# A change to a kernel

A Trainium2 kernel in raw Bass. Each change is traced through the code before it is run; then its result is given, and at the end why.

## The inputs

From the reference program:

~~~python
D_MODEL = 1024
BATCH = 1
SEQ = 256
DEPTH = 2
DEC_BATCH = 8
DEC_SEQ = 1
PAST_LEN = 1024
PAGE_SIZE = 128
PLE_DIM = 256
SSD_EXPAND = 2
SSD_D_INNER = SSD_EXPAND * D_MODEL
SSD_HEADDIM = 64
SSD_HEADS = SSD_D_INNER // SSD_HEADDIM
SSD_GROUPS = 4
SSD_HPG = SSD_HEADS // SSD_GROUPS
SSD_STATE = 128
SSD_CONV = 4
SSD_CHUNK = 128
SSD_CONV_DIM = SSD_D_INNER + 2 * SSD_GROUPS * SSD_STATE
SSD_IN_DIM = SSD_D_INNER + SSD_CONV_DIM + SSD_HEADS
NSA_HEADS = 16
NSA_KV_HEADS = 4
NSA_REP = NSA_HEADS // NSA_KV_HEADS
NSA_HEAD_DIM = D_MODEL // NSA_HEADS
NSA_BLOCK = 64
NSA_TOP_BLOCKS = 16
NSA_WINDOW = 512
NSA_QBLK = 16
NSA_KV_SLOTS = 4
NSA_IN_DIM = NSA_HEADS * NSA_HEAD_DIM + 6 * NSA_KV_HEADS * NSA_HEAD_DIM + 3 * NSA_HEADS
N_EXPERTS = 16
N_EXPERT_GROUPS = 4
EXPERTS_PER_GROUP = N_EXPERTS // N_EXPERT_GROUPS
MOE_TOP_K = 2
D_FF_EXPERT = 512
N_SSD_LAYERS = (DEPTH + 1) // 2
N_NSA_LAYERS = DEPTH // 2
DEEPNORM_ALPHA = (2.0 * DEPTH) ** 0.25
LN_EPS = 1e-5
~~~

The reference program's inputs, by name, type and shape:

~~~text
x_prompt: float32 [1, 256, 1024]
x_sample: float32 [8, 1, 1024]
state_ssm: float32 [1, 8, 32, 64, 128]
state_conv: float32 [1, 8, 3, 3072]
cache_kv: float32 [1, 80, 128, 4, 4, 64]
cache_win: float32 [1, 8, 512, 2, 4, 64]
page_table: int32 [8, 8]
p_prompt: float32 [2, 1, 256, 256]
p_sample: float32 [2, 8, 1, 256]
ssd_w_in: float32 [1, 1024, 5152]
ssd_conv_w: float32 [1, 4, 3072]
ssd_conv_b: float32 [1, 3072]
ssd_dt_bias: float32 [1, 32]
ssd_a_log: float32 [1, 32]
ssd_d: float32 [1, 32]
ssd_norm_g: float32 [1, 2048]
ssd_w_out: float32 [1, 2048, 1024]
nsa_w_in: float32 [1, 1024, 2608]
nsa_pos_w: float32 [1, 2, 64, 4]
nsa_w_out: float32 [1, 1024, 1024]
ln1_g: float32 [2, 1024]
ln1_b: float32 [2, 1024]
ln2_g: float32 [2, 1024]
ln2_b: float32 [2, 1024]
router_w: float32 [1024, 16]
router_bias: float32 [16]
moe_w_gate: float32 [2, 16, 1024, 512]
moe_w_up: float32 [2, 16, 1024, 512]
moe_w_down: float32 [2, 16, 512, 1024]
ple_proj: float32 [2, 256, 1024]
ple_gate: float32 [2, 1024, 1024]
~~~

## The kernel

This version passes the check below. Parts that the changes do not touch are left out, as marked.

~~~python
from contextlib import ExitStack
import numpy as np
import concourse.bass as bass
from concourse import mybir
F32 = mybir.dt.float32
I32 = mybir.dt.int32
ALU = mybir.AluOpType
ACT = mybir.ActivationFunctionType
AX = mybir.AxisListType
P = 128
D = 1024
KD = D // P
SEQ = 256
DB = 8
T = SEQ + DB
QT = SEQ // P
DI, HD, NH, NG, NS, NCONV = 2048, 64, 32, 4, 128, 4
# ... lines 18 to 20 left out
AH, AKV, REP, BLK, WIN, PAST, PAGE = 16, 4, 4, 64, 512, 1024, 128
NPG = PAST // PAGE
NBP = PAST // BLK
# ... lines 24 to 26 left out
CH = 4096
# ... lines 28 to 37 left out
def trunk(nc, I, O):
    root = ExitStack()
    with root:
        def sem(name):
            return root.enter_context(nc.semaphore(name))
        def keep(name, shape, dt=F32):
            return root.enter_context(nc.sbuf_tensor(name, shape, dt))
# ... lines 45 to 47 left out
        xT = keep("xT", [P, KD, T])
# ... lines 49 to 62 left out
        dve_step, act_step, pool_step = (Chain(sem(n)) for n in ("dve_step", "act_step", "pool_step"))
        ld_const, ld_u = sem("ld_const"), [sem(f"ld_unit{n}") for n in range(8)]
        ld_chunk = [sem("ld_chunk0"), sem("ld_chunk1")]
# ... lines 66 to 68 left out
        chunk = [ring[:, 1, c * CH:(c + 1) * CH] for c in range(3)]
        def load_chunk(sp, c, src):
            sp.dma_start(chunk[c][:, 0:src.shape[1]], src).then_inc(ld_chunk[c], 16)
# ... lines 72 to 76 left out
        def load_unit(sp, L, n, dst, part=slice(0, CH)):
# ... lines 78 to 86 left out
        ld_cmp, c_used = [sem(f"ld_cmp{n}") for n in range(3)], sem("c_used")
        cmp_slot = lambda b: (b + 2) % 3
# ... lines 89 to 91 left out
        def load_cmp(sp, b, page):
            for n in range(NPG):
                sp.dma_start(cmp_buffer(b)[:, n], I["cmp_pages"][bass.ds(page[b * NPG + n], 1)].rearrange("a p c t -> (a p) c t")).then_inc(ld_cmp[cmp_slot(b)], 16)
        def cmp_multiply(eng, b, a):
            x = cmp_buffer(b)[:, :, a, :].rearrange("p n (c l) -> p n c l", l=BLK)
            return eng.tensor_tensor(x, x, wb[:, a:a + 1, :].unsqueeze(1).to_broadcast([P, NPG, 2, BLK]), ALU.mult)
# ... lines 98 to 118 left out
        with ExitStack() as ssd:
            def sb(name, shape, dt=F32):
                return ssd.enter_context(nc.sbuf_tensor(name, shape, dt))
# ... lines 122 to 125 left out
            na = sb("neg_a", [NH, 1])
# ... lines 127 to 167 left out
            pt = [ssd.enter_context(nc.psum_tensor(f"ss{i}", [P, 512], F32)) for i in range(8)]
# ... lines 169 to 199 left out
            with nc.Block() as block:
                @block.sync
                def _(sp):
# ... lines 203 to 220 left out
                    sp.dma_start(xT[:, 0, :], x_src[:, 0, :]).then_inc(ld_x, 16)
                    sp.dma_start(xT[:, 1:4, :], x_src[:, 1:4, :]).then_inc(ld_x1, 16)
                    sp.dma_start(wk[0][:, 512:2048], I["ssd_w_in"][wk_src[0]][:, 512:2048]).then_inc(ld_half, 16)
                    sp.dma_start(xT[:, 4:8, :], x_src[:, 4:8, :]).then_inc(ld_x2, 16)
# ... lines 225 to 343 left out
                def _(act):
# ... lines 345 to 367 left out
                    def root(g):
# ... lines 369 to 375 left out
                    A(na[:], heads[:, 1:2], ACT.Exp).then_inc(tile_taken, 1)
# ... lines 377 to 447 left out
                def _(pe):
                    tr, mm = nc.tensor.transpose, nc.tensor.matmul
                    tri = m384[:, 0:P]
                    def conv_tile(m, ks=range(KD)):
# ... lines 452 to 456 left out
                        wc = wk[s].rearrange("p (k n) -> p k n", k=KD)
# ... lines 458 to 461 left out
                    def z_tile(j):
# ... lines 463 to 467 left out
                        wc = wk[c % 3].rearrange("p (k n) -> p k n", k=KD)
                        for k in range(KD):
                            last = mm(z_bank[:, 0:T], wc[:, k, (j % 4) * P:(j % 4 + 1) * P], xT[:, k, :], start=k == 0, stop=k == KD - 1)
# ... lines 471 to 478 left out
                    def cumulate():
# ... lines 480 to 488 left out
                        mm(aux[0:2 * NH, SEQ:2 * SEQ], both[0], m384[:, 0:SEQ], start=True, stop=False, skip_group_check=True)
                        mm(aux[0:2 * NH, SEQ + P:2 * SEQ], both[1], tri, start=False, stop=True, skip_group_check=True).then_inc(cum_pe, 1)
# ... lines 491 to 525 left out
                    def y_pair(j):
# ... lines 527 to 530 left out
                        for s in range(2):
                            h, half = 2 * j + s, 64 * s
                            mm(yb[half:half + 64, 0:SEQ], xd[:, 0, h * HD:(h + 1) * HD], mm_[:, h % 4, 0:SEQ], start=True, stop=False, skip_group_check=True)
                        for s in range(2):
                            h, half = 2 * j + s, 64 * s
                            mm(yb[half:half + 64, P:SEQ], xd[:, 1, h * HD:(h + 1) * HD], mm_[:, h % 4, SEQ:3 * P], start=False, stop=True,
                               skip_group_check=True).then_inc(y_done, 1)
# ... lines 538 to 581 left out
                    for k in range(KD):
                        last = mm(pt[0][0:NH, 0:T], wdt[:, k, :], xT[:, k, :], start=k == 0, stop=k == KD - 1)
# ... lines 584 to 645 left out
                def _(dve):
# ... lines 647 to 707 left out
                    V.tensor_scalar(na[:], na[:], -1.0, None, ALU.mult)
# ... lines 709 to 712 left out
                    V.tensor_scalar(dta, dt[:], na[:, 0:1], None, ALU.mult).then_inc(dt_ready, 1)
# ... lines 714 to 799 left out
                    for m in range(KD):
                        dve.wait_ge(o_done, d0 + m + 1)
                        V.scalar_tensor_tensor(xT[:, m, :], xT[:, m, :], ALPHA, o_bank[m][:, 0:T], ALU.mult, ALU.add).then_inc(o_taken, 1)
        nc.clear_and_free_semaphores(ssd_sems)
        class Norm:
            def __init__(self, L, which):
                self.use = 2 * L + which
# ... lines 807 to 813 stand in the diff
            gathered, packed, gu_half, gu_done, silu_ok, hid_ok, turned, ht_ok, down_done, ys_ok, sc_done, acc_ok = moe_sems
            tile3 = [(0, P), (P, P), (SEQ, DB)]
            NF, NP2 = FF // P, NE // 2
            n1, n2, n8 = NP2 * L, 2 * NP2 * L, 8 * NP2 * L
            with ExitStack() as st:
                def sb(name, shape, dt=F32):
                    return st.enter_context(nc.sbuf_tensor(f"{name}{L}", shape, dt))
# ... lines 821 to 829 left out
                xg = sb("x_packed", [P, KD, 2 * CAP])
# ... lines 831 to 835 left out
                route = sb("token_and_gates", [P, 3, 1 + NE])
                sel1 = sb("slot_onehot", [P, 3, NE * CAP])
                idxf, idxi, gcol = sb("slot_token", [P, NP2]), sb("slot_token_int", [P, NP2], I32), sb("slot_gate", [P, NP2])
                xtok = [xrow[:, 0, :], xrow[:, 1, :], ys[:]]
                over = xrow[:].rearrange("p a b -> p (a b)")
                osg, ohu, gox = over[:, 0:T], over[:, T:2 * T], over[0:NE, 2 * T:3 * T]
                ohid = over[:, 3 * T:(3 + NF) * T].rearrange("p (f t) -> p f t", f=NF)
                rs, sgm = sgt[:, 0:2, :], sgt[:, 2:4, :]
                gb = [st.enter_context(nc.psum_tensor(f"mg{L}{n}", [P, 512], F32)) for n in range(2)]
                hb = [st.enter_context(nc.psum_tensor(f"mh{L}{n}", [P, 512], F32)) for n in range(2)]
                ob = [st.enter_context(nc.psum_tensor(f"mo{L}{n}", [P, 512], F32)) for n in range(4)]
                scaled = sel1[:].rearrange("p q s -> p (q s)")[:, 0:(KD + 1) * (T + 2)].rearrange("p (k t) -> p k t", k=KD + 1)
                log_ev = sg[:, 0:T]
                gate_ev = xg[:].rearrange("p k c -> p (k c)")[:, 0:2 * (T + 2)].rearrange("p (a t) -> p a t", a=2)
                gate_bank = [ob[2], ob[3], ob[0], gb[0], ob[1], gb[1]]
                s_mean, s_cent, s_sq, s_var, s_sqrt, s_rs, s_gc, s_out = ln_sems
                ln_a, ln_b = Norm(L, 0), Norm(L, 1)
                ua = ln_a.use
# ... lines 854 to 859 left out
                xtr_bank = [gb[0], ob[0], ob[1], gb[1], gb[0], ob[0]]
                sc_bank = [ob[2], ob[3], ob[1], hb[0], hb[1], ob[1], hb[0], hb[1]]
                last_bank = [gb[0], gb[1], ob[0], ob[1], hb[0], gb[0], gb[1], ob[0]]
                p_bank = [ob[2 + n % 2] for n in range(KD)]
                o_ld, o_dve, o_pe, o_act = over_sems[L]
                NPE, NDV = 1 + NF + KD, 1 + 2 * NF + KD
                def overflow(eng, body, first=None, last=None):
                    n = eng.value_load(most[0:1, 0:1], min_val=0, max_val=T)
                    with eng.If(n > CAP):
# ... lines 869 to 874 left out
                with nc.Block() as block:
                    @block.sync
                    def _(sp):
# ... lines 878 to 891 left out
                        if L == 0:
                            page = [page_number(sp, n) for n in range(2 * NPG)]
# ... lines 894 to 911 left out
                        if out is not None:
                            for m in range(0, KD, 2):
                                sp.wait_ge(e_out, KD * L + m + 2)
                                store(sp, out[:, m:m + 2, :], xT[:, m:m + 2, :])
                    @block.tensor
                    def _(pe):
# ... lines 918 to 927 left out
                        mm(gb[0][:, 0:T], ones[:], tile_sum, start=True, stop=False)
                        mm(gb[0][:, 0:T], ones[:], xT[:, KD - 1, :], start=False, stop=True).then_inc(s_mean, 1)
                        for k in range(KD):
                            last = mm(ob[3][:, 0:NE], ln_a.b[:, k:k + 1].to_broadcast([P, P]), rw[:, k, :], start=k == 0, stop=k == KD - 1)
                        last.then_inc(a_small, 1)
                        for k in range(KD):
                            pe.wait_ge(s_sq, KD * ua + k + 1)
                            last = mm(gb[1][:, 0:T], ones[:], acc[:, k, :], start=k == 0, stop=k == KD - 1)
                        last.then_inc(s_var, 1)
                        pe.wait_ge(s_gc, KD * (ua + 1))
                        for k in range(KD):
                            c = slice(32 * (k % 4), 32 * (k % 4) + 32)
                            last = mm(hb[0][c, 0:T], rwg[:, k, :], xT[:, k, :], start=k < 4, stop=k >= 4, skip_group_check=True)
                        last.then_inc(r_log, 1)
                        pe.wait_ge(s_sqrt, ua + 1)
                        for q, (t0, n) in enumerate(tile3):
                            last = tr(ob[2][0:n, q:q + 1], rs[0:1, 1, t0:t0 + n], ident[0:1, 0:1])
                        last.then_inc(a_small, 1)
                        pe.wait_ge(r_evac, L + 1)
                        for q, (t0, n) in enumerate(tile3):
                            last = mm(hb[1][0:n, q * NE:(q + 1) * NE], log_ev[:, t0:t0 + n], fold[:, 0:NE], start=True, stop=True)
                        last.then_inc(r_turn, 1)
                        def turn_x(c):
# ... lines 951 to 953 left out
                            for a in range(4):
                                last = tr(xtr_bank[c][0:n, a * P:(a + 1) * P], xT[:, 4 * (c % 2) + a, t0:t0 + n], ident[:])
# ... lines 956 to 962 left out
                        for q, (t0, n) in enumerate(tile3):
                            for p in range(q):
                                mm(hb[0][0:n, q * NE:(q + 1) * NE], ones[:, 0:n], insel[:, p, :], start=p == 0, stop=False)
                            last = mm(hb[0][0:n, q * NE:(q + 1) * NE], tri[0:n, 0:n], insel[0:n, q, :], start=q == 0, stop=True)
                        last.then_inc(r_rank, 1)
                        project(2)
                        def slot_token(i, q, bank, at):
                            n = tile3[q][1]
                            return mm(bank[:, at:at + 1 + NE], sel1[0:n, q, i * P:(i + 1) * P], route[0:n, q, :], start=q == 0, stop=q == 2)
                        pe.wait_ge(r_gate, 2 * L + 2)
                        pe.wait_ge(r_xtok, 6 * L + 6)
                        for i in range(2):
                            pe.wait_ge(r_slots, 6 * L + 2 * i + 2)
                            for q in range(3):
                                last = slot_token(i, q, ob[i], 0)
                            last.then_inc(r_idx, 1)
                            project(3 + i)
                        for q, (t0, n) in enumerate(tile3):
                            last = mm(hb[1][:, 0:NE], ones[0:n, :], insel[0:n, q, :], start=q == 0, stop=q == 2)
                        last.then_inc(r_rank, 1)
                        project(5)
                        def gates_over():
                            pe.wait_ge(e_pre, KD * (L + 1))
                            pe.wait_ge(r_over, 2 * L + 1)
                            for q, (t0, n) in enumerate(tile3):
                                last = tr(ob[2][0:NE, t0:t0 + n], gover[0:n, q, :], ident[0:n, 0:n])
                            last.then_inc(r_got, 1)
                        def turn_rows(i):
                            pe.wait_ge(row[i % 2], 16 * (4 * L + i // 2 + 1))
                            for a in range(2):
                                for k in range(4):
                                    last = tr(gb[a][:, k * P:(k + 1) * P], xrow[:, i % 2, (4 * a + k) * P:(4 * a + k + 1) * P], ident[:])
# ... lines 995 to 997 left out
                        def gate(i):
# ... lines 999 to 1006 left out
                            for k in range(KD):
                                if k % 4 == 0:
                                    pe.wait_ge(packed, n2 + 2 * i + k // 4 + 1)
                                for s in range(2):
                                    last = mm(hb[0][s * CAP:(s + 1) * CAP, :], xg[:, k, s * CAP:(s + 1) * CAP],
# ... lines 1012 to 1015 left out
                        def up(i):
# ... lines 1017 to 1020 left out
                            for k in range(KD):
                                if i < NP2 - 2 and k == KD - 2:
# ... lines 1023 to 1026 left out
                                    slot_token(i + 2, 0, ob[1], T)
                                for s in range(2):
                                    last = mm(hb[1][s * CAP:(s + 1) * CAP, :], xg[:, k, s * CAP:(s + 1) * CAP],
                                              unit(6 * i + 2 + s)[:, k * FF:(k + 1) * FF], start=k == 0, stop=k == KD - 1)
                            last.then_inc(gu_done, 1)
                        def turn(i):
                            pe.wait_ge(hid_ok, n1 + i + 1)
                            for f in range(NF):
                                last = tr(ob[0][:, f * P:(f + 1) * P], hid[:, f * P:(f + 1) * P], ident[:])
                            last.then_inc(turned, 1)
                        def down(i):
# ... lines 1038 to 1042 left out
                            for a in range(2):
                                if i >= 1:
                                    pe.wait_ge(acc_ok, n8 + 8 * (i - 1) + 1 + a)
                                for k in range(NF):
                                    for s in range(2):
                                        o = k * D + a * 512
                                        last = mm(ob[2 + a][s * CAP:(s + 1) * CAP, :], ht[:, k, s * CAP:(s + 1) * CAP], unit(6 * i + 4 + s)[:, o:o + 512],
                                                  start=k == 0, stop=k == NF - 1)
                                last.then_inc(down_done, 1)
                        def scatter(i, d0=0, d1=KD):
                            pe.wait_ge(r_tok, 15 * L + max(3, 2 * i + 1))
                            for d in range(d0, d1):
                                pe.wait_ge(ys_ok, n2 + 2 * i + (1 + d // 4 if i == NP2 - 1 else 2))
                                if i == NP2 - 1:
                                    bank = last_bank[d]
                                    pe.wait_ge(acc_ok, n8 + 8 * i + d - 4 if d >= 5 else n8 + 8 * (i - 1) + (7 if d == 4 else 6))
                                else:
                                    bank = sc_bank[d]
                                    if d >= 5:
                                        pe.wait_ge(acc_ok, n8 + 8 * i + d - 2)
                                mm(bank[:, 0:T], ys[:, d * P:(d + 1) * P], sgt[:, i, :], start=True, stop=True).then_inc(sc_done, 1)
# ... lines 1064 to 1066 left out
                        for i in range(NP2):
# ... lines 1068 to 1071 left out
                            if i < NP2 - 2:
                                slot_token(i + 2, 1, ob[1], T)
                                slot_token(i + 2, 2, ob[1], T).then_inc(r_idx, 1)
# ... lines 1075 to 1084 left out
                        def over_experts(e):
                            pe.wait_ge(o_dve, NDV * e + 2)
                            mm(gb[0][:, 0:T], ones[0:NE, :], gox, start=True, stop=True).then_inc(o_pe, 1)
                            pe.wait_ge(o_ld, 48 * e + 48)
                            for f in range(NF):
                                if f >= 1:
                                    pe.wait_ge(o_dve, NDV * e + 2 + 2 * f)
                                for w in range(2):
                                    wt = ring[:, 1, w * CH:(w + 1) * CH].rearrange("p (k n) -> p k n", k=KD)
                                    for k in range(KD):
                                        last = mm(hb[w][:, 0:T], wt[:, k, f * P:(f + 1) * P], xT[:, k, :], start=k == 0, stop=k == KD - 1)
                                last.then_inc(o_pe, 1)
                            wt = ring[:, 1, 2 * CH:3 * CH].rearrange("p (k n) -> p k n", k=NF)
                            for d in range(KD):
                                pe.wait_ge(o_dve, NDV * e + 2 + 2 * NF + d)
                                for k in range(NF):
                                    last = mm(ob[0][:, 0:T], wt[:, k, d * P:(d + 1) * P], ohid[:, k, :], start=k == 0, stop=k == NF - 1)
# ... lines 1102 to 1106 left out
                        for m in range(KD):
# ... lines 1108 to 1110 left out
                            if m >= 6:
                                pe.wait_ge(e_evac, KD * L + m - 5)
                            wc = unit(n).rearrange("p (k n) -> p k n", k=KD)
                            for k in range(KD):
                                if m == 0:
                                    ln_b.scaled_ready(pe, k)
                                last = mm(gate_bank[m % 6][:, 0:T + 2], wc[:, k, (m % 4) * P:(m % 4 + 1) * P], scaled[:, k, :], start=k == 0, stop=k == KD - 1)
                            last.then_inc(e_done, 1)
                            if m == 0:
                                pe.wait_ge(ln_total, L + 1)
                                mm(hb[0][:, 0:T], ones[:], rs[:, 0, :], start=True, stop=True).then_inc(s_mean, 1)
# ... lines 1122 to 1127 stand in the diff
                        def take_projected(m):
                            act.wait_ge(e_proj, KD * L + m + 1)
                            A_(ple[:, m, :], p_bank[m][:, 0:T], ACT.Copy).then_inc(e_pre, 1)
                        for k in range(KD):
                            act.wait_ge(s_cent, KD * ua + k + 1)
                            A_(acc[:, k, :], xT[:, k, :], ACT.Square, scale=1.0 / 32).then_inc(s_sq, 1)
                        act.wait_ge(s_var, ua + 1)
                        A_(rs[:, 1, :], gb[1][:, 0:T], ACT.Sqrt, bias=epst[:, 0:1]).then_inc(s_sqrt, 1)
# ... lines 1136 to 1147 left out
                        def pack(i):
                            for a in range(2):
# ... lines 1150 to 1152 left out
                                for k in range(4 * a, 4 * a + 4):
                                    last = A_(xg[:, k, :], gb[a][:, (k % 4) * P:(k % 4 + 1) * P], ACT.Identity, scale=ln_a.g[:, k:k + 1], bias=ln_a.b[:, k:k + 1])
                                last.then_inc(packed, 1)
                        def take_y(i, a):
# ... lines 1157 to 1163 left out
                            A_(ys[:, a * 512:(a + 1) * 512], ob[2 + a][:], ACT.Copy).then_inc(ys_ok, 1)
# ... lines 1165 to 1167 left out
                        for k in range(KD):
                            act.wait_ge(s_rs, KD * ua + k + 1)
                            A_(xT[:, k, :], xT[:, k, :], ACT.Identity, scale=ln_a.g[:, k:k + 1], bias=ln_a.b[:, k:k + 1]).then_inc(s_out, 1)
                        for i in range(NP2):
# ... lines 1172 to 1174 left out
                            A_(sg[:], hb[0][:], ACT.Silu).then_inc(silu_ok, 1)
                            if i == 0:
                                act.wait_ge(r_got, L + 1)
                                A_(gto[:], ob[2][0:NE, 0:T], ACT.Copy)
# ... lines 1179 to 1181 left out
                            A_(ht[:].rearrange("p f c -> p (f c)"), ob[0][:], ACT.Copy).then_inc(ht_ok, 1)
# ... lines 1183 to 1187 left out
                        def over_silu(e):
                            for f in range(NF):
                                act.wait_ge(o_pe, NPE * e + f + 2)
                                A_(osg, hb[0][:, 0:T], ACT.Silu).then_inc(o_act, 1)
# ... lines 1192 to 1196 left out
                        for k in range(KD):
                            act.wait_ge(s_cent, KD * ln_b.use + k + 1)
                            A_(xT[:, k, :], acc[:, k, :], ACT.Square).then_inc(s_sq, 1)
                        act.wait_ge(s_var, ln_b.use + 1)
                        A_(rs[:, 1, :], hb[1][:, 0:T], ACT.Sqrt, scale=1.0 / D, bias=epst[:, 0:1]).then_inc(s_sqrt, 1)
                        A_(sg[0:1, FF - 1:FF], epst[0:1, 0:1], ACT.Sigmoid)
                        for m in range(KD):
                            act.wait_ge(e_evac, KD * L + m + 1)
                            if m >= 2:
                                act.wait_ge(e_out, KD * L + m - 1)
# ... lines 1207 to 1210 left out
                    def _(pool):
                        for i in range(NP2):
# ... lines 1213 to 1219 left out
                            if i == 1:
                                pool.wait_ge(r_xtr, 6 * L + 6)
                                pool.wait_ge(ln_inv, 2 * L + 1)
                                for k in range(KD):
                                    nc.gpsimd.tensor_tensor(xT[:, k, :], xT[:, k, :], rs[:, 1, :], ALU.mult).then_inc(s_rs, 1)
# ... lines 1225 to 1232 left out
                        for k in range(1, KD):
                            pool.wait_ge(s_sq, KD * ln_b.use + k + 1)
                            a = xT[:, 0, :] if k == 1 else rs[:, 1, :]
                            if k < KD - 1:
                                pool_step(pool, G.tensor_tensor(rs[:, 1, :], a, xT[:, k, :], ALU.add))
                            else:
                                G.tensor_tensor(rs[:, 1, :], a, xT[:, k, :], ALU.add).then_inc(ln_squares, 1)
# ... lines 1240 to 1243 left out
                    def _(dve):
                        V = nc.vector
                        V.memset(logit, 0.0)
                        V.tensor_scalar(route[:, :, 0:1], tokid[:].unsqueeze(2), -EMPTY, None, ALU.add)
# ... lines 1248 to 1251 left out
                        dve_step(dve, V.tensor_scalar(rs[:, 0, :], gb[0][:, 0:T], 1.0 / D, None, ALU.mult))
                        for k in range(KD):
                            V.tensor_tensor(xT[:, k, :], xT[:, k, :], rs[:, 0, :], ALU.subtract).then_inc(s_cent, 1)
                        dve.wait_ge(a_small, 2 * L + 1)
                        V.tensor_copy(bias_row, ob[3][:, 0:NE]).then_inc(a_taken, 1)
                        dve.wait_ge(r_log, L + 1)
                        V.tensor_copy(log_ev, hb[0][:, 0:T]).then_inc(r_evac, 1)
                        dve.wait_ge(a_small, 2 * L + 2)
                        V.reciprocal(rtok[0:DB, 2:3], ob[2][0:DB, 2:3])
                        dve_step(dve, V.reciprocal(rtok[:, 0:2], ob[2][:, 0:2]))
                        dve.wait_ge(r_turn, L + 1)
                        for q, (t0, n) in enumerate(tile3):
                            last = V.scalar_tensor_tensor(logit[0:n, q, :], hb[1][0:n, q * NE:(q + 1) * NE], rtok[0:n, q:q + 1], bias_row[0:n, :], ALU.mult, ALU.add)
# ... lines 1265 to 1296 left out
                        for q0, q1, n in ((0, 2, P), (2, 3, DB)):
                            pk = hb[0][0:n, q0 * NE:q1 * NE].rearrange("p (q e) -> p q e", e=NE)
                            i1 = V.tensor_tensor(slot[0:n, q0:q1, :], pk, insel[0:n, q0:q1, :], ALU.mult)
                        dve_step(dve, i1)
                        def onehot(e0, e1):
                            for q0, q1, n in ((0, 2, P), (2, 3, DB)):
                                V.tensor_tensor(sel1[0:n, q0:q1, e0 * CAP:e1 * CAP].rearrange("p q (e c) -> p q e c", c=CAP),
                                                slot[0:n, q0:q1, e0:e1].unsqueeze(3).to_broadcast([n, q1 - q0, e1 - e0, CAP]),
                                                iota64[0:n, :].unsqueeze(1).unsqueeze(1).to_broadcast([n, q1 - q0, e1 - e0, CAP]), ALU.is_equal).then_inc(r_slots, 1)
                        def slot_gates(i, n, bank, at):
                            at0 = bank[:, at:at + 17 * n].rearrange("p (i c) -> p i c", c=17)[:, :, 0]
                            V.tensor_scalar(idxi[:, i:i + n], at0, EMPTY, None, ALU.add).then_inc(r_tok, 1)
                            V.tensor_scalar(idxf[:, i:i + n], at0, EMPTY, None, ALU.add)
                            for h in range(2):
                                r = slice(64 * h, 64 * h + 64)
                                i1 = V.tensor_copy(gcol[r, i:i + n], bank[r, at + 1 + 2 * i:at + 1 + 2 * i + 19 * n].rearrange("p (i c) -> p i c", c=19)[:, :, h])
                            dve_step(dve, i1)
# ... lines 1314 to 1317 left out
                        for q0, q1, n in ((0, 2, P), (2, 3, DB)):
                            pk = hb[0][0:n, q0 * NE:q1 * NE].rearrange("p (q e) -> p q e", e=NE)
                            i1 = V.tensor_scalar(gover[0:n, q0:q1, :], pk, CAP + 0.5, None, ALU.is_gt)
                        dve_step(dve, i1)
# ... lines 1322 to 1324 left out
                        for i in range(2):
                            dve.wait_ge(r_idx, 8 * L + i + 1)
                            slot_gates(i, 1, ob[i], 0)
                        V.reciprocal(rs[:, 1, :], rs[:, 1, :]).then_inc(ln_inv, 1)
                        dve.wait_ge(r_rank, 2 * L + 2)
                        dve_step(dve, V.tensor_reduce(cmax[:], hb[1][0:1, 0:NE], AX.X, ALU.max))
# ... lines 1331 to 1335 left out
                        dve_step(dve, V.tensor_scalar(acc[:], xT[:], ALPHA, None, ALU.mult))
                        def add(i, d0=0, d1=KD):
                            for d in range(d0, d1):
                                bank = last_bank[d] if i == NP2 - 1 else sc_bank[d]
# ... lines 1340 to 1342 left out
                                V.tensor_tensor(acc[:, d, :], acc[:, d, :], bank[:, 0:T], ALU.add).then_inc(acc_ok, 1)
                        for i in range(NP2):
# ... lines 1345 to 1348 left out
                            V.tensor_tensor(hid[:], hb[1][:], sg[:], ALU.mult).then_inc(hid_ok, 1)
                            if i >= 1:
                                add(i - 1, 0, 5 if i == NP2 - 1 else KD)
                            if i < NP2 - 2:
                                dve.wait_ge(r_idx, 8 * L + i + 3)
                                slot_gates(i + 2, 1, ob[1], T)
# ... lines 1355 to 1357 left out
                        def over_add(e):
                            dve.wait_ge(o_dve, NDV * e + 1)
                            V.tensor_scalar(gox, gto[:], ident[0:NE, bass.ds(e, 1)], None, ALU.mult).then_inc(o_dve, 1)
                            for f in range(NF):
                                dve.wait_ge(o_act, NF * e + f + 1)
                                V.tensor_tensor(ohu, hb[1][:, 0:T], osg, ALU.mult).then_inc(o_dve, 1)
                                dve.wait_ge(o_dve, NDV * e + 3 + 2 * f)
                                V.tensor_tensor(ohid[:, f, :], gb[0][:, 0:T], ohu, ALU.mult).then_inc(o_dve, 1)
                            for d in range(KD):
                                dve.wait_ge(o_pe, NPE * e + NF + d + 2)
                                V.tensor_tensor(acc[:, d, :], acc[:, d, :], ob[0][:, 0:T], ALU.add).then_inc(o_dve, 1)
# ... lines 1369 to 1374 left out
                        add(NP2 - 2, 5, KD)
                        add(NP2 - 1)
                        dve.wait_ge(s_mean, ln_b.use + 1)
                        dve_step(dve, V.tensor_scalar(rs[:, 0, :], hb[0][:, 0:T], 1.0 / D, None, ALU.mult))
# ... lines 1379 to 1389 stand in the diff
                        dve_step(dve, V.tensor_tensor(rs[:, 0, :], rs[:, 0, :], scaled[:, KD, 0:T], ALU.mult))
                        def finish(m):
                            dve.wait_ge(e_sig, KD * L + m + 1)
                            dve_step(dve, V.tensor_tensor(sgm[:, m % 2, :], sgm[:, m % 2, :], ple[:, m, :], ALU.mult))
                            dve.wait_ge(s_out, KD * ln_b.use + m + 1)
                            V.tensor_tensor(xT[:, m, :], sgm[:, m % 2, :], acc[:, m, :], ALU.add).then_inc(e_out, 1)
                        for m in range(KD):
                            dve.wait_ge(e_done, KD * L + m + 1)
                            if m >= 2:
                                dve.wait_ge(e_sig, KD * L + m - 1)
                            ev = gate_ev[:, m % 2, :]
                            dve_step(dve, V.tensor_tensor(ev, gate_bank[m % 6][:, 0:T + 2], scaled[:, KD, :], ALU.mult))
# ... lines 1402 to 1407 stand in the diff
            def sb(name, shape, dt=F32):
                return nsa.enter_context(nc.sbuf_tensor(name, shape, dt))
            qT = ring_b[:, 0:KD * T].rearrange("p (k t) -> p k t", k=KD)
            kvT = ring_c[:, 0:KVT * T].rearrange("p (k t) -> p k t", k=KVT)
# ... lines 1412 to 1436 left out
            nmx, sums, rcp, ex_ = sb("d_negmax", [P, 3]), sb("d_sum", [P, 3]), sb("d_rcp", [P, 3]), sb("excluded", [P, 2])
            pnd = sb("p_new_diag", [P, 2, DB])
            ptd = sb("d_probs_T", [P, 12, P])
            k18 = sb("d_small_keys", [P, 2, DB, 2 + NBP])
            pcd, pnt = sb("d_pcmp_T", [NBP, P]), sb("d_pnew_T", [DB, 2, P])
            ctmp = ss[:, 0:4 * SEQ].rearrange("p (a t) -> p a t", a=4)
            qbd = chunk[2][:, 0:2 * DB * 144].rearrange("p (a c) -> p a c", a=2)
            od = chunk[2][:, 2 * DB * 144:2 * DB * 144 + 512]
            pb = [nsa.enter_context(nc.psum_tensor(f"na{i}", [P, 512], F32)) for i in range(8)]
            pt, dp = pb[0:6], pb[6:8]
            kv_buf = [ring[:, 0, n * CH:(n + 1) * CH] for n in range(3)] + chunk[0:2]
            KV_SLOT = (1, 2, 0, 3, 4, 1, 2, 0, 3, 4, 1, 2)
            kv_dmas = lambda j: 4 if j in (4, 5, 8, 11) else 16
            kv_landed = lambda j: sum(16 * kv_dmas(m) for m in range(j + 1) if KV_SLOT[m] == KV_SLOT[j])
            tile_done, tile_taken, d0, t0 = proj_done, proj_taken, JC + 1 + KD, 2 * JC + 1 + KD
            o_done, o_taken = proj_done, proj_taken
            od0, ot0 = (n + JC + 2 * KD + KVT + 2 for n in (0, JC))
# ... lines 1454 to 1470 left out
            def load_kv(sp, j, page):
                s = KV_SLOT[j]
                for g in range(4):
# ... lines 1474 to 1483 left out
                    for q in range(4):
                        src = I[table][bass.ds(page[b * NPG + first + q], 1)].rearrange("a p c -> (a p) c")
                        sp.dma_start(kv_buf[s][:, (4 * g + q) * 256:(4 * g + q + 1) * 256], src).then_inc(ld_kv[s], 16)
            with nc.Block() as block:
                @block.sync
                def _(sp):
                    page = {}
                    def read_pages(b):
                        for n in range(b * NPG, (b + 1) * NPG):
# ... lines 1493 to 1505 left out
                    def read_odd(half):
                        for b in range(1, DB, 2):
                            for n in range(4):
                                page[b * NPG + 4 * half + n] = page_number(sp, b * NPG + 4 * half + n)
# ... lines 1510 to 1538 left out
                    load_unit(sp, 1, 5, chunk[2])
# ... lines 1540 to 1544 left out
                def _(pool):
                    nc.gpsimd.memset(qbd, 0.0).then_inc(q_zero, 1)
                    for b in range(1, DB):
                        pool.wait_ge(ld_cmp[cmp_slot(b)], 16 * NPG * (b // 3 + 1))
                        for a in range(2, 4):
                            cmp_multiply(nc.gpsimd, b, a).then_inc(c_mult, 1)
# ... lines 1551 to 1557 left out
                def _(pe):
                    tr, mm = nc.tensor.transpose, nc.tensor.matmul
                    for m in range(NT):
                        c, s = m // 4, (m // 4) % 2
                        if m % 4 == 0:
                            pe.wait_ge(ld_chunk[s], n_base[s] + 16 * (c // 2 + 1))
                        if m >= 8:
# ... lines 1565 to 1572 stand in the diff
                        if pair:
                            pe.wait_ge(soft_done, 4 * pair)
                        for half in range(2):
                            r = slice(64 * half, 64 * half + 64)
                            mm(pt[half][:, 0:P], qT[r, i, 0:P], kvT[r, kt, 0:P], start=True, stop=True)
# ... lines 1578 to 1589 left out
                    def values(pair):
                        i, v = pair // 2, pair % 2
                        ob = pt[4 + i % 2]
                        if v == 0:
# ... lines 1594 to 1597 left out
                            mm(ob[:, 0:SEQ], vci[:, i, :], pct[:], start=True, stop=False, skip_group_check=True)
                        pe.wait_ge(pts_ok, 2 * pair + 2)
                        for half in range(2):
                            vw = slice(v * 256 + (2 * (i // 4) + half) * 64, v * 256 + (2 * (i // 4) + half) * 64 + 64)
                            mm(ob[64 * half:64 * half + 64, 0:SEQ], vtok[:, 0, vw], pts[:, half, 0:SEQ], start=False, stop=False, skip_group_check=True)
                        for half in range(2):
                            vw = slice(v * 256 + (2 * (i // 4) + half) * 64, v * 256 + (2 * (i // 4) + half) * 64 + 64)
                            mm(ob[64 * half:64 * half + 64, P:SEQ], vtok[:, 1, vw], pts[:, half, SEQ:3 * P], start=False, stop=v == 1,
                               skip_group_check=True).then_inc(pv_ok, 1)
# ... lines 1607 to 1667 left out
                    def dec_values(j):
# ... lines 1669 to 1672 left out
                        if r == 0:
                            for v in range(2):
                                for g in range(4):
                                    mm(o[g], pnt[:, v, 32 * g:32 * g + 32], vnew[:, v * 256:(v + 1) * 256], start=v == 0, stop=False, skip_group_check=True)
                            for g in range(4):
                                mm(o[g], pcd[:, 32 * g:32 * g + 32], vcd[:, 2 * g + t, :], start=False, stop=False, skip_group_check=True)
                        pe.wait_ge(ld_kv[s], kv_landed(j))
                        v4 = kv_buf[s].rearrange("p (g q c) -> p g q c", g=4, q=4)
                        for q in range(4):
                            for g in range(4):
                                last = mm(o[g], ptd[:, 4 * r + q, 32 * g:32 * g + 32], v4[:, g, q, :], start=False, stop=r == 2 and q == 3, skip_group_check=True)
# ... lines 1684 to 1760 left out
                    for m in range(KD):
# ... lines 1762 to 1767 left out
                        wc = kv_buf[3 * (m // 4)].rearrange("p (k n) -> p k n", k=KD)
                        for k in range(KD):
                            if m == 0:
                                pe.wait_ge(ot_ok, k + 1)
                            last = mm(pb[m % 4][:, 0:T], wc[:, k, (m % 4) * P:(m % 4 + 1) * P], oT[:, k, :], start=k == 0, stop=k == KD - 1)
                        last.then_inc(o_done, 1)
                @block.scalar
                def _(act):
                    A_ = nc.scalar.activation
                    page = {}
                    def load_batch(b):
                        for n in range(b * NPG, (b + 1) * NPG):
# ... lines 1780 to 1783 left out
                    for m in range(NT):
# ... lines 1785 to 1787 left out
                        if m < KD:
                            A_(qT[:, m, :], pb[m % 8][:, 0:T], ACT.Copy, scale=QS).then_inc(tile_taken, 1)
                        elif m < NT - 1:
                            A_(kvT[:, m - KD, :], pb[m % 8][:, 0:T], ACT.Copy).then_inc(tile_taken, 1)
                        else:
                            A_(gT_[:], pb[m % 8][0:3 * AH, 0:T], ACT.Sigmoid).then_inc(tile_taken, 1)
# ... lines 1794 to 1842 left out
                def _(dve):
                    V = nc.vector
                    def compress(b):
                        dve.wait_ge(ld_cmp[cmp_slot(b)], 16 * NPG * (b // 3 + 1))
                        cmp_multiply(V, b, 0)
                        dve_step(dve, cmp_multiply(V, b, 1))
# ... lines 1849 to 1853 left out
                    for a in range(4):
                        i1 = cmp_sum(V, 0, a)
                    i1.then_inc(c_used, 1)
                    V.memset(kcx[:], 0.0)
                    i1 = V.memset(vx[:], 0.0)
                    dve_step(dve, i1)
# ... lines 1860 to 1863 left out
                    for p in range(2):
                        for half in range(2):
                            r = slice(64 * half, 64 * half + 64)
                            i1 = V.tensor_copy(qbd[r, p, :].rearrange("q (b c) -> q b c", c=144)[:, :, 8 * p + 4 * half:8 * p + 4 * half + 4],
                                               qT[r, 4 * p:4 * p + 4, SEQ:T].rearrange("q r b -> q b r"))
                    i1.then_inc(q_ok, 1)
                    dve.wait_ge(tile_taken, t0 + KD + 4)
                    for a in range(4):
                        i1 = V.tensor_tensor(ctmp[:, a, :].rearrange("p (n l) -> p n l", l=BLK), kvT[:, a, 0:SEQ].rearrange("p (n l) -> p n l", l=BLK),
                                             wb[:, a:a + 1, :].to_broadcast([P, 4, BLK]), ALU.mult)
                    dve_step(dve, i1)
                    V.tensor_reduce(kc[:].rearrange("p a n -> p (a n)"), ctmp[:].rearrange("p a (n l) -> p (a n) l", l=BLK), AX.X, ALU.add).then_inc(kc_ok, 1)
                    dve.wait_ge(kc_ok, 1)
                    for p in range(2):
                        for half in range(2):
                            r, base = slice(64 * half, 64 * half + 64), 288 * p + 16 * half
                            V.tensor_copy(kcx[r, p, half, :], kc[r, p, :])
                            i1 = V.tensor_copy(vx[r, base:base + 272].rearrange("q (r c) -> q r c", c=68)[:, :, 0:4],
                                               kc[r, 2 + p:3 + p, :].to_broadcast([64, 4, 4]))
                    i1.then_inc(kc_ok, 1)
# ... lines 1884 to 1968 left out
                    for u in range(NU):
# ... lines 1970 to 1981 left out
                        if u == 1:
                            dve.wait_ge(pc_tr, 1)
                            V.tensor_copy(pct[:], pt[5][0:64, 0:SEQ]).then_inc(pct_ok, 1)
                            for p in range(2):
                                V.tensor_copy(k18[:, p, :, 0:1], kvT[:, K_SEL + p, SEQ:T].unsqueeze(2))
                                V.tensor_copy(k18[:, p, :, 1:2], kvT[:, K_WIN + p, SEQ:T].unsqueeze(2))
                                i1 = V.tensor_copy(k18[:, p, :, 2:2 + NBP], kcd[:, p, :, :])
                            i1.then_inc(k18_ok, 1)
# ... lines 1990 to 2016 left out
                    for p in range(2):
                        for half in range(2):
                            for t in range(2):
                                r, h0 = slice(64 * half, 64 * half + 64), 8 * p + 4 * half
                                i1 = V.tensor_copy(oT[r, 4 * p:4 * p + 4, SEQ:T].rearrange("q r (g t) -> q t g r", t=2)[:, t],
                                              dp[1][r, (2 * t + p) * P:(2 * t + p + 1) * P].rearrange("q (g x h) -> q x g h", x=2, h=AH)[:, t, :, h0:h0 + 4])
                    i1.then_inc(o_dec, 1)
                    out_tile(KD - 1)
                    for m in range(KD):
                        dve.wait_ge(o_done, od0 + m + 1)
                        V.scalar_tensor_tensor(xT[:, m, :], xT[:, m, :], ALPHA, pb[m % 4][:, 0:T], ALU.mult, ALU.add).then_inc(o_taken, 1)
# ... lines 2028 to 2132 left out
~~~

## The check

Each version is built for the chip and then run in the instruction-level simulator with its race detector on. The run must end, and the outputs must be finite and agree with the reference within bounds. A version can fail by a data race, a semaphore race, a deadlock, NaN or inf, wrong values, a read of memory that it has not written, or a refusal by the build. The simulator fills memory that was never written with NaN and refuses most reads of bytes that still belong to an earlier tile. The race detector takes semaphore waits and drains, with what follows from them, as order. Queue order serves between TensorE's matmuls and transposes, except in the row-tile case below; on another engine it does not order a compute instruction's write after an earlier compute instruction's read, whatever the distance. It also counts as data races, when nothing orders them, two engines on one PSUM bank and 32-partition quadrant, reads included; two matmuls from different row tiles of one tiling mode into one bank and quadrant; and two Pool instructions in which different Q7 cores both read or both write the same 16 partitions, the cores being counted from each operand's start partition. A wait on an engine's compute instruction covers its earlier compute instructions. Most reads of SBUF or PSUM bytes last written under another tensor's name are refused, padding included.

## Change 1, to the kernel above

~~~diff
--- before.py
+++ after.py
@@ -807,7 +807,7 @@
                 self.g, self.b = lnp[:, L, 2 * which, :], lnp[:, L, 2 * which + 1, :]
             def scaled_ready(self, eng, k):
                 eng.wait_ge(ln_sems[-2], KD * self.use + k + 1)
-        CAP, EMPTY = 64, 512.0
+        CAP, EMPTY, AHEAD = 64, 512.0, 6
         def tail(L, out=None):
             ld_p, e_done, e_sig, e_out, e_proj, e_pre, e_evac = ple_sems
             r_log, r_sig, r_turn, r_gate, r_rank, r_slots, r_xtr, r_xtok, r_idx, r_tok, r_rows, r_got, r_over, r_evac, r_row0, r_row1 = router_sems
@@ -1122,6 +1122,13 @@
                             if m == 2:
                                 pe.wait_ge(ln_squares, L + 1)
                                 mm(hb[1][:, 0:T], ones[:], rs[:, 1, :], start=True, stop=True).then_inc(s_var, 1)
+                        if L == 0:
+                            wc = chunk[0].rearrange("p (k n) -> p k n", k=KD)
+                            pe.wait_ge(ld_chunk[0], 16)
+                            pe.wait_ge(e_evac, 4)
+                            for k in range(AHEAD):
+                                pe.wait_ge(e_out, k + 1)
+                                mm(gb[0][:, 0:T], wc[:, k, 0:P], xT[:, k, :], start=k == 0, stop=False, skip_group_check=True)
                     @block.scalar
                     def _(act):
                         A_ = nc.scalar.activation
@@ -1379,11 +1386,6 @@
                         for k in range(KD):
                             dve.wait_ge(s_gc, KD * ln_b.use + k + 1)
                             V.tensor_tensor(acc[:, k, :], acc[:, k, :], rs[:, 0, :], ALU.subtract).then_inc(s_cent, 1)
-                        if L == 0:
-                            dve.wait_ge(ld_cmp[cmp_slot(0)], 16 * NPG)
-                            for a in range(4):
-                                i1 = cmp_multiply(V, 0, a)
-                            dve_step(dve, i1)
                         dve.wait_ge(s_sqrt, ln_b.use + 1)
                         V.reciprocal(scaled[:, KD, 0:T], rs[:, 1, :]).then_inc(ln_inv, 1)
                         dve.wait_ge(ln_inv, 2 * L + 2)
@@ -1402,6 +1404,13 @@
                             V.scalar_tensor_tensor(ev[:, 0:T], rs[:, 0, :], ev[:, T + 1:T + 2], ev[:, 0:T], ALU.mult, ALU.add).then_inc(e_evac, 1)
                             if m >= 1:
                                 finish(m - 1)
+                            if L == 0 and 4 <= m <= 6:
+                                if m == 4:
+                                    dve.wait_ge(ld_cmp[cmp_slot(0)], 16 * NPG)
+                                for a in ((0,), (1, 2), (3,))[m - 4]:
+                                    i1 = cmp_multiply(V, 0, a)
+                                if m == 6:
+                                    dve_step(dve, i1)
                         finish(KD - 1)
         tail(0)
         with ExitStack() as nsa:
@@ -1565,8 +1574,8 @@
                             pe.wait_ge(tile_taken, t0 + m - 7)
                         M = P if m < NT - 1 else 3 * AH
                         wc = chunk[s][:, 0:KD * (512 if m < NT - 1 else M)].rearrange("p (k n) -> p k n", k=KD)
-                        for k in range(KD):
-                            last = mm(pb[m % 8][0:M, 0:T], wc[:, k, (m % 4) * P:(m % 4) * P + M], xT[:, k, :], start=k == 0, stop=k == KD - 1)
+                        for k in range(AHEAD if m == 0 else 0, KD):
+                            last = mm(pb[m % 8][0:M, 0:T], wc[:, k, (m % 4) * P:(m % 4) * P + M], xT[:, k, :], start=k == 0, stop=k == KD - 1, skip_group_check=m == 0)
                         last.then_inc(tile_done, 1)
                     def score(pair):
                         i, kt = pair // 2, (K_WIN if pair % 2 else K_SEL) + pair // 8
~~~

### Trace

1. The hunks, in order.
 - Hunk 1 adds the constant `AHEAD = 6` at the level of `tail` and the NSA code.
 - Hunk 2, TensorE in tail, only for L == 0 and after the eight gate tiles: waits on `ld_chunk[0]`, `e_evac` and `e_out`, then six matmuls `chunk[0]` × `xT[:, k, :]` into `gb[0][:, 0:T]`, with start at k = 0 and no stop.
 - Hunk 3, VectorE: removes one wait on `ld_cmp`, four `cmp_multiply` on buffer 0, and one `dve_step`.
 - Hunk 4 puts those four multiplies into trips m = 4, 5, 6 of the gate loop, with the same wait and step.
 - Hunk 5, TensorE in NSA: tile m = 0 runs only k = 6, 7, into `pb[0]`, with start never true.

2. `AHEAD`. It is bound beside `CAP, EMPTY`, before `def tail`, and the NSA block lies in the same function `trunk`, so both uses see 6. `CAP` and `EMPTY` keep their values.

3. Is `gb[0]` free when the early matmuls start? `gate_bank = [ob[2], ob[3], ob[0], gb[0], ob[1], gb[1]]`, used as `gate_bank[m % 6]`.
 - m = 3 uses `gb[0]`. m = 6 and 7 go to `ob[2]` and `ob[3]`, so `gb[0]` serves only m = 3.
 - Its only printed gate-phase reader is `V.tensor_tensor(ev, gate_bank[m % 6]...)`, which comes before the `e_evac` increment of the same trip. `pe.wait_ge(e_evac, 4)` is met by trip m = 3 and covers that read.
 - The mean and variance of the second norm sit in `hb[0]` and `hb[1]`. `last_bank` and overflow reads of `gb[0]` come earlier on VectorE. The bank is idle.

4. Is `xT[:, k, :]` final? `finish(m)` writes `xT[:, m, :]` and increments `e_out`. With L = 0 the values run 1 to 8, so `e_out >= k + 1` means columns 0 to k are written: k = 0 needs 1, k = 3 needs 4, k = 5 needs 6. VectorE alone increments it in the printed lines, in order. No printed line writes `xT` again until the final residual in NSA, which waits for `o_done` from TensorE and so follows these reads.

5. Can those waits hang? `finish(5)` runs in trip m = 6, which needs `e_done` 7. TensorE has issued all eight gate tiles before the new block. ScalarE's sigmoid for m waits on `e_evac` m + 1 and `e_out` m − 1, neither of which depends on the new block. VectorE's printed waits in the gate loop (`e_done`, `e_sig`, `s_out`, `ld_cmp`) do not need it either. No cycle forms here.

6. Are the weights there? `load_chunk` fills `chunk[c]` and adds 16 to `ld_chunk[c]`. The NSA loop waits `n_base[s] + 16 * (c // 2 + 1)`, that is `n_base[0] + 16` for m = 0.
 - The new wait is a literal 16, equal to it only if `n_base[0]` is 0. The lines defining `n_base`, and the one issuing this load in tail, are left out.
 - If the load stood in the NSA block this would hang; if the semaphore had been counted earlier, the wait would be short. Neither can be established from the print, so the point stays open as a risk, not a finding.

7. Are the operands the same as in the old product? NSA m = 0 reads `chunk[0][:, 0:KD*512]` = 4096 columns as (k n) with n = 512, columns 0 to 127. The new view is `chunk[0]`, 4096 columns with k = 8, so n = 512, and `wc[:, k, 0:P]`. They are identical. Output is 128 × 264 fp32, 1056 bytes, inside one bank. k = 0..5 early and 6..7 later make all eight terms once.

8. Do the two halves meet in one bank? In tail the PSUM tensors are entered as `gb` (2), `hb` (2), `ob` (4): eight banks of [P, 512] fp32, with `gb[0]` first. In NSA `pb` takes eight, `pb[0]` first. All PSUM is eight banks of 2 KiB, so both fill it. If the allocator hands out from the bottom after the stack closes, both are bank 0. The allocator itself is not printed.

9. Do the written-bits carry? By the Trainium skill's page on PSUM, the `first_mm` matmul clears the bits of the whole bank over the quadrants it writes, then each write sets its columns, and VectorE and ScalarE change none. The k = 0 matmul covers all four quadrants. Nothing printed writes bank 0 between k = 5 and the NSA start: the NSA TensorE body begins with the m loop at m = 0, and m = 1..7 use other banks. So k = 6, 7 find the bits set and add. Tile m = 8 returns to `pb[0]` with its own start.

10. Is the cross-name accumulation refused? The bytes are last written as `gb[0]`, then added to as `pb[0]`. The check refuses most reads of bytes last written under another name. A matmul names PSUM only as its destination, and the adding is done by the accumulator according to the bits. The later ScalarE read `A_(qT[:, m, :], pb[m % 8][:, 0:T], ...)` meets bytes last written by k = 7 under `pb[0]`, all 264 columns. Whether the simulator counts the accumulation itself as such a read is not said; this is the main doubt. The group check is put aside by `skip_group_check` on all eight matmuls.

11. What leaves with the removed VectorE block? One wait on `ld_cmp` and one on the engine's own completion.
 - The next instruction, the reciprocal into `scaled[:, KD, 0:T]`, waits on `s_sqrt` for its input, and `dve.wait_ge(ln_inv, 2 * L + 2)` then covers all earlier VectorE work before `rs[:, 0, :]` is rewritten.
 - L = 1 never ran the removed block and uses exactly this sequence, so nothing leaned on the lost waits.

12. The moved multiplies. m = 4 does a = 0 after `ld_cmp >= 128`, m = 5 does a = 1, 2, and m = 6 does a = 3 with `dve_step`. The four slices are disjoint and in place. Both operands start at partition 0. The last step covers the earlier three, so `cmp_sum(V, 0, a)` in NSA is ordered. The chain still gains one step for L = 0. Pool starts at b = 1, so nobody else touches buffer 0's product. The load had landed even for the earlier position.

13. Overwriting of `chunk[0]`: the early reads precede the NSA tiles on TensorE, so a later `tile_done` covers them too. The reload's own wait is among the left-out lines.

14. Weighing. The order of `xT`, the bank's release, the bits and the moved multiplies all close on printed lines. The riskiest access is the k = 6 matmul adding into `pb[0]` over a sum begun as `gb[0]`. It holds through `start=k == 0` in the tail and the matching first place of `gb[0]` and `pb[0]`. A refusal of that accumulation as a foreign read would come first if it happened, with the literal 16 next. The forecast is a pass, with real doubt.

Verdict before the run: it passes the check (chance of passing: 58 in 100).

### Result

The version read memory that it had not written, or went out of bounds.

~~~text
RuntimeError: Attempt to read data for psum tensor na0 (id: 17) accessed memory that's potentially conflicting with
  - mg00 (line 844, 
~~~

## Trying a fix

Step 10 names this fault as its main doubt. The message reads `na0` (id 17), which is `pb[0]`, against `mg00`, made at line 844 as `gb[0]`; the rest is cut. One PSUM tensor must live through both blocks, so that both halves of the sum share its name.

~~~diff
--- before.py
+++ after.py
@@ -842,5 +842,5 @@
                 ohid = over[:, 3 * T:(3 + NF) * T].rearrange("p (f t) -> p f t", f=NF)
                 rs, sgm = sgt[:, 0:2, :], sgt[:, 2:4, :]
-                gb = [st.enter_context(nc.psum_tensor(f"mg{L}{n}", [P, 512], F32)) for n in range(2)]
+                gb = [q0_bank if L == 0 and n == 0 else st.enter_context(nc.psum_tensor(f"mg{L}{n}", [P, 512], F32)) for n in range(2)]
                 hb = [st.enter_context(nc.psum_tensor(f"mh{L}{n}", [P, 512], F32)) for n in range(2)]
                 ob = [st.enter_context(nc.psum_tensor(f"mo{L}{n}", [P, 512], F32)) for n in range(4)]
@@ -1413,6 +1413,8 @@
                                     dve_step(dve, i1)
                         finish(KD - 1)
+        nsa = ExitStack()
+        q0_bank = nsa.enter_context(nc.psum_tensor("q0_bank", [P, 512], F32))
         tail(0)
-        with ExitStack() as nsa:
+        with nsa:
             def sb(name, shape, dt=F32):
                 return nsa.enter_context(nc.sbuf_tensor(name, shape, dt))
@@ -1452,5 +1454,5 @@
             qbd = chunk[2][:, 0:2 * DB * 144].rearrange("p (a c) -> p a c", a=2)
             od = chunk[2][:, 2 * DB * 144:2 * DB * 144 + 512]
-            pb = [nsa.enter_context(nc.psum_tensor(f"na{i}", [P, 512], F32)) for i in range(8)]
+            pb = [q0_bank] + [nsa.enter_context(nc.psum_tensor(f"na{i}", [P, 512], F32)) for i in range(1, 8)]
             pt, dp = pb[0:6], pb[6:8]
             kv_buf = [ring[:, 0, n * CH:(n + 1) * CH] for n in range(3)] + chunk[0:2]
~~~

All eight products now go to `q0_bank`, so `k = 6` adds to bytes of its own name. Each phase still holds eight banks: one shared and seven of its own, and the tail's seven close before the NSA block takes its seven. The shared bank leaves with `nsa`, before the second tail. The literal 16 on `ld_chunk[0]` rests on left-out lines and remains the main risk; the moved multiplies weigh less. Chance of passing: 85 in 100.

The patched version passed the check.

The run confirms that the accumulation is accepted once both blocks use `q0_bank`, and that the kept literal 16 raises no fault in the check; the patched version was not run on a chip. The patch gives up no part of the change, but it only quiets the check: the same matmuls form the same sum, now under one name. What it adds is that the two halves share a bank by construction and no longer by the allocator's choice. "must live through both blocks" is too strong: the partial sum could also be evacuated and added later. "before the second tail" rests on left-out lines.

## Why change 1 failed

The check's rule decides: most reads of bytes last written under another tensor's name are refused, and a matmul without start reads the sum that it adds to. Before the change, `start=k == 0` made that tile overwrite its bank and read nothing old.

The Trainium skill's PSUM page says the written-bits belong to physical PSUM and aliasing tensors share them, so this sum would add correctly on a chip where `gb[0]` and `pb[0]` are the same bank, as the message's overlap indicates: only the checker objects (not run).

The trace in hindsight. Step 10 went wrong. It asked the right question, then leaned on "A matmul names PSUM only as its destination" and left the rest as "not said". Step 9 had just found that k = 6 and 7 "find the bits set and add", and adding needs the stored value. Three printed facts were enough to apply the check's rule: `f"mg{L}{n}"` names the tail's bank, `f"na{i}"` names the NSA one, and `start=k == 0` is never true for k = 6 or 7.

Step 14 ranked this refusal first and still forecast a pass, treating matching physical banks as enough.

Step 6's doubt over the literal `pe.wait_ge(ld_chunk[0], 16)` proved no fault in this check: the patched version kept that line and passed with it.

To carry over. When a PSUM accumulation is split across two allocation scopes, check that every matmul without start adds to bytes written under its own tensor's name, because this check counts the accumulation as a read even where the physical bank is the same.
